# A change to a kernel

A Trainium2 kernel in Tile. Each change is traced through the code before it is run; then its result is given, and at the end why.

## The inputs

From the reference program:

~~~python
D_MODEL = 1024
BATCH = 1
SEQ = 1024
DEPTH = 1
DEC_BATCH = 1
DEC_SEQ = 256
PAST_LEN = 128
F32 = jnp.float32
N_MIXERS = 4
EXPAND = 2
E_WIDTH = EXPAND * D_MODEL
NORM_EPS = 1e-6
CHUNK = 64
HG_DK = 128
HG_HEADS = E_WIDTH // HG_DK
HG_DV = E_WIDTH // HG_HEADS
HY_EMB = 33
HY_BANDS = (HY_EMB - 1) // 2
HY_FH = 64
HY_INNER = 2
HY_SHORT = 3
HY_FAST_DECAY = 0.3
HY_SLOW_DECAY = 1.5
HY_TARGET = 1e-2
HY_FILTER_SCALE = 0.05
RT_HEADS = 4
RT_QK = D_MODEL
RT_DK = RT_QK // RT_HEADS
RT_DV = E_WIDTH // RT_HEADS
RT_ROPE_BASE = 10000.0
LRU_CONV = 4
LRU_BLOCKS = 16
LRU_BS = E_WIDTH // LRU_BLOCKS
LRU_C = 8.0
N_HG = len(range(0, DEPTH, N_MIXERS))
N_HY = len(range(1, DEPTH, N_MIXERS))
N_RT = len(range(2, DEPTH, N_MIXERS))
N_LRU = len(range(3, DEPTH, N_MIXERS))
kernel_name = 'hybrid_bidir_interleaved_encoder'
~~~

The reference program's inputs, by name, type and shape:

~~~text
x_prompt: float32 [1, 1024, 1024]
x_sample: float32 [1, 256, 1024]
c_prompt: float32 [1, 1024]
c_sample: float32 [1, 1024]
ada_w: float32 [1, 1024, 3072]
ada_b: float32 [1, 3072]
norm_g: float32 [1, 1024]
final_g: float32 [1024]
hg_lb: float32 [2, 2048]
hg_w_in: float32 [1, 1024, 10240]
hg_norm_g: float32 [1, 128]
hg_w_out: float32 [1, 2048, 1024]
hy_w_in: float32 [0, 1024, 8192]
hy_b_in: float32 [0, 8192]
hy_conv_w: float32 [0, 3, 6144]
hy_conv_b: float32 [0, 6144]
hy_f_w1: float32 [0, 33, 64]
hy_f_b1: float32 [0, 64]
hy_f_w2: float32 [0, 2, 64, 64]
hy_f_b2: float32 [0, 2, 64]
hy_f_wout: float32 [0, 64, 4096]
hy_f_freq: float32 [0, 64]
hy_skip: float32 [0, 2048]
hy_w_out: float32 [0, 2048, 1024]
rt_w_in: float32 [0, 1024, 6144]
rt_gn_g: float32 [0, 2048]
rt_w_out: float32 [0, 2048, 1024]
lru_w_in: float32 [0, 1024, 4096]
lru_conv_w: float32 [0, 4, 2048]
lru_conv_b: float32 [0, 2048]
lru_gate_w: float32 [0, 2, 2, 16, 128, 128]
lru_gate_b: float32 [0, 2, 2, 2048]
lru_lambda: float32 [0, 2, 2048]
lru_w_out: float32 [0, 2048, 1024]
~~~

## The kernel

This version passes the check below.

~~~python
import itertools
from contextlib import ExitStack
import concourse.bass as bass
import concourse.tile as tile
from concourse import bass_utils, mybir
from concourse.masks import make_identity
from concourse._compat import with_exitstack
F32 = mybir.dt.float32
F32R = mybir.dt.float32r
BF16 = mybir.dt.bfloat16
U32 = mybir.dt.uint32
AF = mybir.ActivationFunctionType
ALU = mybir.AluOpType
PE = mybir.EngineType.PE
PSUM = bass.MemoryType.PSUM
DRAM = bass.MemoryType.DRAM
P = 128
D = 1024
KT = D // P
E = 2048
NH = 16
TP = 1024
TS = 256
T = TP + TS
NT = T // P
C = 64
EPS = 1e-6
SEGS = ((0, 512), (512, 512), (1024, 256))
HP = 400
LAG = (2.0, 7.0)
PACE = (1.3, 0.98)
LAG_LAST = 3.0
PACE_LAST = 0.8
PACE_TAIL = 0.9
LEAD = 5
FIRST = (0, 8)
LAST = (7, 9)
@with_exitstack
def kernel_body(
    ctx: ExitStack,
    tc: tile.TileContext,
    x_prompt: bass.AP,
    x_sample: bass.AP,
    c_prompt: bass.AP,
    c_sample: bass.AP,
    ada_w: bass.AP,
    ada_b: bass.AP,
    norm_g: bass.AP,
    final_g: bass.AP,
    hg_lb: bass.AP,
    hg_w_in: bass.AP,
    hg_norm_g: bass.AP,
    hg_w_out: bass.AP,
    y_prompt: bass.AP,
    y_sample: bass.AP,
):
    nc = tc.nc
    pe, act, dve, pool, sp = nc.tensor, nc.scalar, nc.vector, nc.gpsimd, nc.sync
    w_in = hg_w_in[0].rearrange("(k p) n -> p k n", p=P)
    xs = [x_prompt[0, j * P:(j + 1) * P, :] for j in range(TP // P)] + \
         [x_sample[0, j * P:(j + 1) * P, :] for j in range(TS // P)]
    ys = [y_prompt[0, j * P:(j + 1) * P, :] for j in range(TP // P)] + \
         [y_sample[0, j * P:(j + 1) * P, :] for j in range(TS // P)]
    const = ctx.enter_context(tc.tile_pool(name="const", bufs=1))
    dram = ctx.enter_context(tc.tile_pool(name="dram", bufs=1, space=DRAM))
    ps = ctx.enter_context(tc.tile_pool(name="ps", bufs=1, space=PSUM))
    u_dram = dram.tile([P, NH - 1, T], F32, name="u_dram")
    u_last = dram.tile([P, 1, T], F32, name="u_last")
    gate_dram = dram.tile([2, D], F32, name="gate_dram")
    def pj_bank(name):
        return ps.tile([P, 512], F32, tag="pj", bufs=3, name=name)
    def tu_bank(name):
        return ps.tile([P, 512], F32, tag="tu", bufs=2, name=name)
    ident = const.tile([P, P], F32, name="ident")
    make_identity(nc, ident)
    eps_t = const.tile([P, 1], F32, name="eps_t")
    pool.memset(eps_t, EPS)
    ones_r = const.tile([P, P], F32R, name="ones_r")
    dve.memset(ones_r.bitcast(F32), 1.0 / P)
    lbT = const.tile([P, 2 * NH + 1], F32, name="lbT")
    f_scale = const.tile([P, NH], F32, name="f_scale")
    f_bias = const.tile([P, NH], F32, name="f_bias")
    k_bias = const.tile([P, NH], F32, name="k_bias")
    k_scale = const.tile([P, NH], F32, name="k_scale")
    ng_half = const.tile([P, 1], F32, name="ng_half")
    mod = const.tile([P, 2 * KT, 2], F32, name="mod")
    csT = const.tile([P, KT, 32], F32, name="csT")
    wp = tc.alloc_tile_pool(name="wp", bufs=1, side="right")
    hpool = tc.alloc_tile_pool(name="hpool", bufs=1, side="right")
    h_hi = [hpool.tile([P, KT, sl], F32R, name=f"h_hi{i}") for i, (_, sl) in enumerate(SEGS)]
    h_lo = [hpool.tile([P, KT, sl], F32R, name=f"h_lo{i}") for i, (_, sl) in enumerate(SEGS)]
    def load_w(src, name):
        raw = wp.tile([P, 1024], F32, tag="raw", bufs=2, name=f"{name}_r")
        a, b = src.shape[1], src.shape[2]
        sp.dma_start(raw.rearrange("p (a b) -> p a b", a=a), src)
        hi = wp.tile([P, 1024], F32R, tag="whi", bufs=3, name=f"{name}_h")
        lo = wp.tile([P, 1024], F32R, tag="wlo", bufs=3, name=f"{name}_l")
        act.copy(hi, raw)
        pool.tensor_tensor(lo, raw, hi.bitcast(F32), ALU.subtract)
        return (hi.rearrange("p (a b) -> p a b", a=a), lo.rearrange("p (a b) -> p a b", a=a))
    order = []
    for e in range(NH):
        order += [("q", e), ("ff", e)]
        if e % 2 == 0:
            order.append(("v", e))
        order += [("fb", e), ("z", e)]
    col = {"q": 0, "ff": E, "fb": 2 * E, "z": 4 * E}
    ready = {}
    def fetch(i):
        if i >= len(order):
            return
        kind, e = order[i]
        if kind == "v":
            ready[i] = [load_w(w_in[:, 4 * j:4 * j + 4, 3 * E + e * P:3 * E + (e + 2) * P],
                               f"wv{e}_{j}") for j in range(2)]
        else:
            c = col[kind] + e * P
            ready[i] = load_w(w_in[:, :, c:c + P], f"w{kind}{e}")
    p0 = tc.alloc_tile_pool(name="p0", bufs=1)
    crow = p0.tile([2, D], F32, name="crow")
    sp.dma_start(crow[0:1], c_prompt)
    sp.dma_start(crow[1:2], c_sample)
    aws = []
    for k in range(KT):
        aw = p0.tile([P, 2 * D], F32, tag="aw", bufs=4, name=f"aw{k}")
        sp.dma_start(aw, ada_w[0, k * P:(k + 1) * P, :2 * D])
        aws.append(aw)
        if k == 0:
            lbrow = p0.tile([2 * NH + 1, P], F32, name="lbrow")
            sp.dma_start(lbrow[:2 * NH], hg_lb.rearrange("l (h p) -> (l h) p", p=P))
            sp.dma_start(lbrow[2 * NH:], hg_norm_g)
            abn = p0.tile([24, P], F32, name="abn")
            sp.dma_start(abn[:16], ada_b[0, :2 * D].rearrange("(a p) -> a p", p=P))
            sp.dma_start(abn[16:], norm_g.rearrange("o (a p) -> (o a) p", p=P))
    pool.memset(csT, 0.0)
    cs_ps = tu_bank("cs_ps")
    for k in range(KT):
        pe.transpose(cs_ps[:, 2 * k:2 * k + 2], crow[:, k * P:(k + 1) * P], ident[:2, :2])
    act.activation(csT[:, :, 0:2], cs_ps[:, :2 * KT].rearrange("p (k c) -> p k c", c=2), AF.Silu)
    lb_ps = tu_bank("lb_ps")
    pe.transpose(lb_ps[:, :2 * NH + 1], lbrow, ident[:2 * NH + 1, :2 * NH + 1])
    pe.transpose(lb_ps[:, 64:88], abn, ident[:24, :24])
    dve.tensor_copy(lbT, lb_ps[:, :2 * NH + 1])
    abT = p0.tile([P, 24, 1], F32, name="abT")
    dve.tensor_copy(abT, lb_ps[:, 64:88].unsqueeze(2))
    mod_acc = pj_bank("mod_acc")
    for k in range(KT):
        for j in range(4):
            pe.matmul(mod_acc[32 * j:32 * j + 32, :], csT[:, k, :], aws[k][:, j * 512:(j + 1) * 512],
                      start=k == 0, stop=k == KT - 1)
    mrow = p0.tile([P, 512], F32, name="mrow")
    dve.tensor_copy(mrow, mod_acc)
    mod_ps = tu_bank("mod_ps")
    for c in range(4):
        pe.transpose(mod_ps[:, c * P:(c + 1) * P], mrow[:, c * P:(c + 1) * P], ident)
    mod4 = mod.rearrange("p (j c) r -> p c j r", c=4)
    dve.tensor_copy(mod4, mod_ps.rearrange("p (c j r) -> p c j r", c=4, r=32)[:, :, :, 0:2])
    dve.tensor_tensor(mod, mod, abT[:, :16].broadcast_to([P, 16, 2]), ALU.add)
    dve.tensor_scalar_add(mod[:, KT:], mod[:, KT:], 1.0)
    dve.tensor_tensor(mod[:, KT:], mod[:, KT:], abT[:, 16:].broadcast_to([P, KT, 2]), ALU.mult)
    xp_bank = itertools.cycle((("sc", 2), ("sc", 2), ("tu", 2), ("tu", 2), ("ob", 1)))
    def load_x(si):
        s0, sl = SEGS[si]
        grp = 0 if s0 < TP else 1
        xt = []
        for j in range(s0 // P, (s0 + sl) // P):
            xj = p0.tile([P, D], F32, tag="xj", bufs=7, name=f"xj{j}")
            sp.dma_start(xj, xs[j])
            sq = p0.tile([P, D], F32, tag="sq", bufs=1, name=f"sq{j}")
            ssum = p0.tile([P, 1], F32, tag="ssum", bufs=4, name=f"ssum{j}")
            act.activation(sq, xj, AF.Square, accum_out=ssum)
            rst = p0.tile([P, 1], F32, tag="rst", bufs=4, name=f"rst{j}")
            act.activation(rst, ssum, AF.Sqrt, bias=eps_t, scale=1.0 / D)
            dve.reciprocal(rst, rst)
            dve.tensor_scalar_mul(xj, xj, rst)
            xt.append(xj)
        for k in range(KT):
            tag, bufs = next(xp_bank)
            xp = ps.tile([P, 512], F32, tag=tag, bufs=bufs, name=f"xp{si}_{k}")
            for i, xj in enumerate(xt):
                pe.transpose(xp[:, i * P:(i + 1) * P], xj[:, k * P:(k + 1) * P], ident)
            hv = p0.tile([P, 512], F32, tag="hv", bufs=3, name=f"hv{si}_{k}")
            act.activation(hv[:, :sl], xp[:, :sl], AF.Identity,
                           bias=mod[:, k, grp:grp + 1], scale=mod[:, KT + k, grp:grp + 1])
            hi = h_hi[si][:, k, :]
            dve.tensor_copy(hi, hv[:, :sl])
            (dve if k % 2 else pool).tensor_tensor(h_lo[si][:, k, :], hv[:, :sl],
                                                   hi.bitcast(F32), ALU.subtract)
    for si in range(3):
        load_x(si)
        if si < 2:
            fetch(si)
    def gate_rows():
        aws, acc = {}, []
        def load(k):
            aws[k] = wp.tile([P, 1024], F32, tag="raw", bufs=2, name=f"awg{k}")
            sp.dma_start(aws[k], ada_w[0, k * P:(k + 1) * P, 2 * D:])
        def step(k):
            if k == 0:
                acc.append(pj_bank("gacc"))
            for j in range(4):
                pe.matmul(acc[0][32 * j:32 * j + 32, :256], csT[:, k, :], aws[k][:, j * 256:(j + 1) * 256],
                          start=k == 0, stop=k == KT - 1)
            if k < KT - 1:
                load(k + 1)
                return
            grow = pp.tile([P, 512], F32, tag="kt", bufs=2, name="grow")
            gb_ = grow[:, 256:]
            dve.memset(gb_, 0.0)
            for j in range(4):
                for c in range(2):
                    sp.dma_start(gb_[32 * j + c:32 * j + c + 1],
                                 ada_b[:, 2 * D + j * 256:2 * D + (j + 1) * 256])
            dve.tensor_tensor(grow[:, :256], gb_, acc[0][:, :256], ALU.add)
            for j in range(4):
                sp.dma_start(gate_dram[:, j * 256:(j + 1) * 256], grow[32 * j:32 * j + 2, :256])
        load(0)
        return [lambda k=k: step(k) for k in range(KT)]
    e0 = p0.tile([P, NH], F32, name="e0")
    e1 = p0.tile([P, NH], F32, name="e1")
    mx = p0.tile([P, NH], F32, name="mx")
    dve.tensor_tensor(mx, lbT[:, :NH], lbT[:, NH:2 * NH], ALU.max)
    dve.tensor_tensor(e0, lbT[:, :NH], mx, ALU.subtract)
    dve.tensor_tensor(e1, lbT[:, NH:2 * NH], mx, ALU.subtract)
    act.activation(e0, e0, AF.Exp)
    act.activation(e1, e1, AF.Exp)
    dve.tensor_tensor(e1, e1, e0, ALU.add)
    dve.reciprocal(e1, e1)
    dve.tensor_tensor(e0, e0, e1, ALU.mult)
    dve.tensor_scalar(f_scale, e0, -0.5, 0.5, ALU.mult, ALU.add)
    dve.tensor_tensor(f_bias, e0, f_scale, ALU.add)
    dve.tensor_scalar_mul(k_bias, f_scale, 0.5)
    dve.tensor_scalar_mul(k_scale, f_scale, -0.5)
    dve.tensor_scalar_mul(ng_half, lbT[:, 2 * NH:2 * NH + 1], 0.5)
    p0.release()
    pp = tc.alloc_tile_pool(name="pp", bufs=1)
    reset = pp.tile([P, 512], BF16, name="reset")
    pool.memset(reset, 1.0)
    pool.memset(reset.rearrange("p (n c) -> p n c", c=C)[:, :, 0:1], 0.0)
    m_fw = pp.tile([P, P], F32, name="m_fw")
    m_bw = pp.tile([P, P], F32, name="m_bw")
    pool.memset(m_fw, 1.0)
    pool.memset(m_bw, 1.0)
    pool.affine_select(m_fw, m_fw, pattern=[[1, P]], compare_op=ALU.is_ge, fill=0.0,
                       base=0, channel_multiplier=-1)
    pool.affine_select(m_bw, m_bw, pattern=[[-1, P]], compare_op=ALU.is_ge, fill=0.0,
                       base=0, channel_multiplier=1)
    a_bw = pp.tile([P, 4, P], F32, name="a_bw")
    pool.memset(a_bw, 0.0)
    def t4(tag, bufs, name, si, dt=F32):
        w = SEGS[si][1]
        return pp.tile([P, w], dt, tag=f"{tag}_{w}", bufs=bufs[0] if w == 512 else bufs[1], name=name)
    def chunks(t):
        return t.rearrange("p (n c) -> p n c", c=C)
    def halves(t):
        return t.rearrange("p (n a c) -> p n a c", a=2, c=C)
    v_t, g_t, k_t, q_t, z_t = {}, {}, {}, {}, {}
    f_t, dec_t, a_t, s_t = {}, {}, {}, {}
    def evac_gate(d):
        def f(e, si, acc):
            g = t4("g", (6, 3), f"g{e}_{d}_{si}", si)
            ins = act.activation(g, acc, AF.Tanh, scale=0.5)
            k = t4("k", (3, 2), f"k{e}_{d}_{si}", si)
            pool.tensor_scalar(k, g, k_scale[:, e:e + 1], k_bias[:, e:e + 1], ALU.mult, ALU.add)
            g_t[e, d, si], k_t[e, d, si] = g, k
            return ins
        return f
    def evac_silu(tag, dst):
        def f(e, si, acc):
            t = t4(tag, (3, 1) if tag == "q" else (2, 1), f"{tag}{e}_{si}", si)
            ins = act.activation(t, acc, AF.Tanh, scale=0.5)
            dve.scalar_tensor_tensor(t, t, 1.0, acc, ALU.add, ALU.mult)
            dst[e, si] = t
            return ins
        return f
    evac = {"q": evac_silu("q", q_t), "z": evac_silu("z", z_t), "ff": evac_gate(0), "fb": evac_gate(1)}
    seg_order = {"q": (0, 1, 2), "z": (1, 0, 2), "ff": (0, 1, 2), "fb": (1, 0, 2)}
    def project(kind, e, w, segs):
        hi, lo = w
        for si in segs:
            s0, sl = SEGS[si]
            acc = pj_bank(f"p{kind}{e}_{si}")
            n = 0
            for k in range(KT):
                for a, h in ((hi, h_hi), (hi, h_lo), (lo, h_hi)):
                    pe.matmul(acc[:, :sl], a[:, k, :], h[si][:, k, :],
                              start=n == 0, stop=n == 3 * KT - 1)
                    n += 1
                if k == KT - 1:
                    with tc.high_priority(offset=HP):
                        last = evac[kind](e, si, acc[:, :sl])
                yield 0.65 * sl / 512
        if kind in ("ff", "fb") and (len(segs) == 3 or segs == (2,)):
            with tc.issue_after(last.ins):
                gates(e, 0 if kind == "ff" else 1)
    def project_v(e, w):
        for t in range(NT):
            acc = pj_bank(f"pv{e}_{t}")
            si = min(t // 4, 2)
            c = slice(t * P - SEGS[si][0], (t + 1) * P - SEGS[si][0])
            n = 0
            for k in range(KT):
                hi, lo = w[k // 4]
                for h, a in ((h_hi, hi), (h_hi, lo), (h_lo, hi)):
                    pe.matmul(acc[:, :2 * P], h[si][:, k, c], a[:, k % 4, :],
                              start=n == 0, stop=n == 3 * KT - 1)
                    n += 1
                if k == KT - 1:
                    with tc.high_priority(offset=HP):
                        v = pp.tile([P, 2 * P], F32, tag="v", bufs=11, name=f"vt{e}_{t}")
                        dve.tensor_copy(v, acc[:, :2 * P])
                        v_t[e, t] = v[:, :P]
                        v_t[e + 1, t] = v[:, P:]
                yield 0.33
    def gates(e, d):
        for si in seg_order["ff" if d == 0 else "fb"]:
            g = g_t[e, d, si]
            act.activation(g, g, AF.Ln, bias=f_bias[:, e:e + 1], scale=f_scale[:, e:e + 1])
        mid, last = (32, 63) if d == 0 else (31, 0)
        ca, cb = (0, 1) if d == 0 else (1, 0)
        for si in seg_order["ff" if d == 0 else "fb"]:
            s0, sl = SEGS[si]
            nb, nch = sl // P, sl // C
            g, k, q = g_t[e, d, si], k_t.pop((e, d, si)), q_t[e, si]
            gs = g if d == 0 else g[:, ::-1]
            dve.tensor_tensor_scan(gs, reset[:, :sl], gs, 0.0, ALU.mult, ALU.add)
            qe = t4("qe", (2, 2), f"qe{e}_{d}_{si}", si)
            ke = t4("ke", (2, 2), f"ke{e}_{d}_{si}", si)
            ku = t4("ku", (2, 2), f"ku{e}_{d}_{si}", si)
            xx = t4("xx", (2, 2), f"xx{e}_{d}_{si}", si)
            g3 = chunks(g)
            dve.tensor_tensor(chunks(qe), g3, g3[:, :, mid:mid + 1].broadcast_to([P, nch, C]), ALU.subtract)
            dve.tensor_tensor(chunks(ku), g3[:, :, last:last + 1].broadcast_to([P, nch, C]), g3, ALU.subtract)
            act.activation(ke, qe, AF.Exp, scale=-1.0)
            act.activation(qe, qe, AF.Exp)
            act.activation(ku, ku, AF.Exp)
            act.activation(g, g, AF.Exp)
            g4, q4, k4, u4, x4 = (halves(t) for t in (g, q, k, ku, xx))
            dec = pp.tile([P, nb, 2, 1], F32, tag="dec", bufs=4, name=f"dec{e}_{d}_{si}")
            dve.tensor_copy(dec, g4[:, :, :, last:last + 1])
            ds_ = pp.tile([P, nb], F32, tag="decs", bufs=8, name=f"decs{e}_{d}_{si}")
            dve.tensor_tensor(ds_, dec[:, :, 0, 0], dec[:, :, 1, 0], ALU.mult)
            dec_t[e, d, si] = ds_
            dve.tensor_tensor(ke, ke, k, ALU.mult)
            dve.tensor_tensor(qe, qe, q, ALU.mult)
            dve.tensor_tensor(x4[:, :, ca], u4[:, :, ca], k4[:, :, ca], ALU.mult)
            dve.tensor_tensor(u4[:, :, cb], u4[:, :, cb], k4[:, :, cb], ALU.mult)
            pool.tensor_tensor(u4[:, :, ca], x4[:, :, ca], dec[:, :, cb].broadcast_to([P, nb, C]), ALU.mult)
            dve.tensor_tensor(x4[:, :, cb], g4[:, :, cb], q4[:, :, cb], ALU.mult)
            dve.tensor_tensor(g4[:, :, ca], g4[:, :, ca], q4[:, :, ca], ALU.mult)
            pool.tensor_tensor(g4[:, :, cb], x4[:, :, cb], dec[:, :, ca].broadcast_to([P, nb, C]), ALU.mult)
            f_t[e, d, si] = (qe, ke, ku, x4)
    def attention(e):
        kts = {}
        def used(d, si):
            b0 = SEGS[si][0] // P
            return [(b, b - b0) for b in range(b0, b0 + SEGS[si][1] // P) if b not in (LAST, FIRST)[d]]
        def keys(d, si):
            ku = f_t[e, d, si][2]
            bl = used(d, si)
            tp = tu_bank(f"kt{e}_{d}_{si}")
            for b, i in bl:
                c = slice(i * P, (i + 1) * P)
                pe.transpose(tp[:, c], ku[:, c], ident)
            kt = pp.tile([P, 512], F32, tag="kt", bufs=2, name=f"kts{e}_{d}_{si}")
            c = slice(bl[0][1] * P, (bl[-1][1] + 1) * P)
            dve.tensor_copy(kt[:, c], tp[:, c])
            kts[d, si] = kt
        def states(d, si):
            kt = kts[d, si]
            bl = used(d, si)
            up = tu_bank(f"up{e}_{d}_{si}")
            for b, i in bl if d == 0 else bl[::-1]:
                c = slice(i * P, (i + 1) * P)
                pe.matmul(up[:, c], kt[:, c], v_t[e, b], start=True, stop=True)
            for b, i in bl if d == 0 else bl[::-1]:
                c = slice(i * P, (i + 1) * P)
                s = pp.tile([P, P], F32, tag=f"s{d}", bufs=8, name=f"s{e}_{d}_{b}")
                if b in (FIRST, LAST)[d]:
                    dve.tensor_copy(s, up[:, c])
                else:
                    dve.scalar_tensor_tensor(s, s_t[d, b], dec_t[e, d, si][:, i:i + 1], up[:, c],
                                             ALU.mult, ALU.add)
                s_t[d, b + (1, -1)[d]] = s
        def scores(d, si):
            qe, ke, _, x4 = f_t[e, d, si]
            nb = SEGS[si][1] // P
            ca, cb = (0, 1) if d == 0 else (1, 0)
            sps = ps.tile([P, 4, P], F32, tag="sc", bufs=2, name=f"sc{e}_{d}_{si}")
            for i in range(nb):
                for c in range(2):
                    o = i * P + c * C
                    pe.matmul(sps[c * C:(c + 1) * C, i, c * C:(c + 1) * C],
                              ke[:, o:o + C], qe[:, o:o + C], start=True, stop=True)
                pe.matmul(sps[ca * C:(ca + 1) * C, i, cb * C:(cb + 1) * C],
                          x4[:, i, ca], x4[:, i, cb], start=True, stop=True)
            mshape = [P, nb, P]
            if d == 0:
                dve.memset(sps[32:64, :nb, 0:32], 0.0)
                dve.memset(sps[64:128, :nb, 0:64], 0.0)
                dve.memset(sps[96:128, :nb, 64:96], 0.0)
                a_t[si] = t4("aa", (2, 1), f"aa{e}_{si}", si)
                pool.memset(a_t[si], 0.0)
                dve.copy_predicated(a_t[si].rearrange("p (n c) -> p n c", c=P),
                                    m_fw.bitcast(U32).unsqueeze(1).broadcast_to(mshape), sps[:, :nb])
            else:
                dve.memset(sps[0:32, :nb, 32:64], 0.0)
                dve.memset(sps[0:64, :nb, 64:128], 0.0)
                dve.memset(sps[64:96, :nb, 96:128], 0.0)
                dve.copy_predicated(a_bw[:, :nb], m_bw.bitcast(U32).unsqueeze(1).broadcast_to(mshape),
                                    sps[:, :nb])
                pool.tensor_tensor(a_t[si].rearrange("p (n c) -> p n c", c=P),
                                   a_t[si].rearrange("p (n c) -> p n c", c=P), a_bw[:, :nb], ALU.add)
        obs, mss = {}, {}
        def out(b):
            si = min(b // 4, 2)
            s0, sl = SEGS[si]
            i = b - s0 // P
            if i == 0:
                obs[si] = ps.tile([P, 512], F32, tag="ob", bufs=1, name=f"ob{e}_{si}")
            ob = obs[si]
            c = slice(i * P, (i + 1) * P)
            ops = [(v_t[e, b], a_t[si][:, c])]
            if b not in FIRST:
                ops.append((s_t[0, b], g_t[e, 0, si][:, c]))
            if b not in LAST:
                ops.append((s_t[1, b], g_t[e, 1, si][:, c]))
            for n, (l, r) in enumerate(ops):
                pe.matmul(ob[:, c], l, r, start=n == 0, stop=n == len(ops) - 1)
            if (i + 1) * P == sl:
                sq = t4("qe", (2, 2), f"sq{e}_{si}", si)
                act.activation(sq, ob[:, :sl], AF.Square)
                sh = t4("ku", (2, 2), f"sh{e}_{si}", si, F32R)
                slo = t4("ke", (2, 2), f"sl{e}_{si}", si, F32R)
                dve.tensor_copy(sh, sq)
                dve.tensor_tensor(slo, sq, sh.bitcast(F32), ALU.subtract)
                u = t4("xx", (2, 2), f"u{e}_{si}", si)
                dve.scalar_tensor_tensor(u, ob[:, :sl], ng_half, z_t[e, si], ALU.mult, ALU.mult)
                mss[si] = (sh, slo, u, sq)
        def norm(si):
            s0, sl = SEGS[si]
            sh, slo, u, rs = mss[si]
            ms = tu_bank(f"ms{e}_{si}")
            pe.matmul(ms[:, :sl], ones_r, sh, start=True, stop=False)
            pe.matmul(ms[:, :sl], ones_r, slo, start=False, stop=True)
            act.activation(rs, ms[:, :sl], AF.Ln, bias=eps_t)
            act.activation(rs, rs, AF.Exp, scale=-0.5)
            dve.tensor_tensor(u, u, rs, ALU.mult)
            dst = u_dram[:, e, s0:s0 + sl] if e < NH - 1 else u_last[:, 0, s0:s0 + sl]
            sp.dma_start(dst, u)
        return [lambda f=f, a=a: f(*a) for f, a in (
            (keys, (0, 0)), (scores, (0, 0)), (keys, (0, 1)), (scores, (0, 1)), (states, (0, 0)),
            (keys, (0, 2)), (states, (0, 1)), (scores, (0, 2)), (states, (0, 2)),
            (keys, (1, 1)), (scores, (1, 1)), (keys, (1, 0)), (states, (1, 1)), (scores, (1, 0)),
            (out, (4,)), (out, (5,)), (out, (6,)), (out, (7,)), (keys, (1, 2)), (states, (1, 0)),
            (scores, (1, 2)), (out, (0,)), (norm, (1,)), (out, (1,)), (out, (2,)), (out, (3,)),
            (states, (1, 2)), (out, (8,)), (norm, (0,)), (out, (9,)))], lambda: norm(2)
    def pace_of(e):
        return PACE_LAST if e == NH - 1 else PACE[e % 2]
    def piece(todo):
        with tc.high_priority(offset=HP):
            todo.pop(0)()
    HALF = NH // 2
    wo_h, wo_l, ub, y_acc = {}, {}, {}, {}
    def load_wo(pl, e):
        wo_h[e] = pl.tile([P, D], F32R, name=f"wo_h{e}")
        wo_l[e] = pl.tile([P, D], F32R, name=f"wo_l{e}")
        raw = pa.tile([P, D], F32, tag="wraw", bufs=2, name=f"wo{e}_r")
        sp.dma_start(raw, hg_w_out[0, e * P:(e + 1) * P, :])
        act.copy(wo_h[e], raw)
        (pool if e % 3 == 2 else dve).tensor_tensor(wo_l[e], raw, wo_h[e].bitcast(F32), ALU.subtract)
    def load_u(j, half):
        pl, bufs = (pb, 2) if half else (pa, 3)
        ur = pa.tile([P, HALF, P], F32, tag="ur", bufs=3, name=f"ur{j}_{half}")
        uh = pl.tile([P, HALF, P], F32R, tag="uh", bufs=bufs, name=f"uh{j}_{half}")
        ul = pl.tile([P, HALF, P], F32R, tag="ul", bufs=bufs, name=f"ul{j}_{half}")
        c = slice(j * P, (j + 1) * P)
        if half:
            sp.dma_start(ur[:, :HALF - 1], u_dram[:, HALF:, c])
            sp.dma_start(ur[:, HALF - 1:], u_last[:, :, c])
        else:
            sp.dma_start(ur, u_dram[:, :HALF, c])
        act.copy(uh, ur)
        dve.tensor_tensor(ul, ur, uh.bitcast(F32), ALU.subtract)
        ub[j, half] = (uh, ul)
    y_tags = ("pj", "pj", "pj", "sc", "sc", "ob", "tu", "tu")
    y_bufs = {"pj": 3, "tu": 2, "sc": 2, "ob": 1}
    def y_bank(j, n):
        if (j, n) not in y_acc:
            tag = y_tags[(2 * j + n) % 8]
            y_acc[j, n] = ps.tile([P, 512], F32, tag=tag, bufs=y_bufs[tag], name=f"y{j}_{n}")
        return y_acc[j, n]
    def y_mm(j, ns, e):
        uh, ul = ub[j, e // HALF]
        for u, w, first, last in ((uh, wo_h, True, False), (uh, wo_l, False, False), (ul, wo_h, False, True)):
            for n in ns:
                pe.matmul(y_bank(j, n), u[:, e % HALF, :], w[e][:, n * 512:(n + 1) * 512],
                          start=first and e == 0, stop=last and e == NH - 1)
    def y_ahead():
        for e in range(HALF):
            for j, n in ((0, 0), (0, 1), (1, 0)):
                y_mm(j, (n,), e)
                yield 0.65
    with tc.manual_schedule(engines={PE}):
        todo, held, extra = [], None, []
        credit, credit2, owner = 0.0, 0.0, 0
        for i, (kind, e) in enumerate(order):
            if i == 0:
                continue
            w = ready.pop(i)
            if i == 1:
                wq = ready.pop(0)
                gen = itertools.chain(*[project(kd, 0, ww, (si,)) for si in range(3)
                                        for kd, ww in (("q", wq), ("ff", w))])
            elif kind == "v":
                gen = project_v(e, w)
            else:
                gen = project(kind, e, w, seg_order[kind])
            fetch(i + 1)
            if (kind, e) == ("q", 1):
                extra = gate_rows()
            pace = pace_of(owner)
            for dt in gen:
                credit += dt
                credit2 += dt
                if todo and credit >= pace:
                    piece(todo)
                    credit -= pace
                if extra and credit2 >= 4.0:
                    extra.pop(0)()
                    credit2 = 0.0
            if kind == "fb":
                while todo:
                    piece(todo)
                todo, late = attention(e)
                if held:
                    todo.insert(3, held)
                held = late
                owner = e
                credit = pace_of(e) - (LAG_LAST if e == NH - 1 else LAG[e % 2])
        hpool.release()
        wp.release()
        pa = tc.alloc_tile_pool(name="pa", bufs=1, side="right", reuse_waits="tile")
        load_u(0, 0)
        load_wo(pa, 0)
        load_wo(pa, 1)
        load_u(1, 0)
        for e in range(2, HALF):
            load_wo(pa, e)
        load_u(2, 0)
        todo.append(held)
        for _ in range(LEAD):
            piece(todo)
        credit = 0.0
        for dt in y_ahead():
            credit += dt
            if todo and credit >= PACE_TAIL:
                piece(todo)
                credit -= PACE_TAIL
        while todo:
            piece(todo)
        pp.release()
        pb = tc.alloc_tile_pool(name="pb", bufs=1, reuse_waits="tile")
        for e in range(HALF, NH):
            load_wo(pb, e)
        load_u(0, 1)
        load_u(1, 1)
        fg = pb.tile([P, D], F32, name="fg")
        sp.dma_start(fg, final_g.partition_broadcast(P))
        gb = pb.tile([P, D], F32, name="gb")
        for e in range(HALF):
            y_mm(1, (1,), e)
        for e in range(HALF):
            y_mm(2, (0, 1), e)
        for j in range(NT):
            if j in FIRST:
                sp.dma_start(gb, gate_dram[FIRST.index(j), :].partition_broadcast(P))
            xj = pa.tile([P, D], F32, tag="wraw", bufs=2, name=f"xj2_{j}")
            sp.dma_start(xj, xs[j])
            if j + 3 < NT:
                load_u(j + 3, 0)
            if j < NT - 1:
                for e in range(HALF if j < 3 else 0, NH):
                    y_mm(j, (0, 1), e)
            else:
                for n in range(2):
                    for e in range(NH):
                        y_mm(j, (n,), e)
            if j + 2 < NT:
                load_u(j + 2, 1)
            yt = pb.tile([P, D], F32, tag="yt", bufs=1, name=f"yt{j}")
            ssum = pb.tile([P, 2], F32, tag="ssum2", bufs=2, name=f"ssum2_{j}")
            for n in range(2):
                c = slice(n * 512, (n + 1) * 512)
                dve.tensor_tensor(yt[:, c], y_bank(j, n), gb[:, c], ALU.mult)
                dve.tensor_tensor(yt[:, c], yt[:, c], xj[:, c], ALU.add)
                act.activation(y_bank(j, n), yt[:, c], AF.Square, accum_out=ssum[:, n:n + 1])
            rst = pb.tile([P, 1], F32, tag="rst2", bufs=2, name=f"rst2_{j}")
            dve.tensor_tensor(rst, ssum[:, 0:1], ssum[:, 1:2], ALU.add)
            act.activation(rst, rst, AF.Sqrt, bias=eps_t, scale=1.0 / D)
            dve.reciprocal(rst, rst)
            for n in range(2):
                c = slice(n * 512, (n + 1) * 512)
                dve.scalar_tensor_tensor(yt[:, c], yt[:, c], rst, fg[:, c], ALU.mult, ALU.mult)
                sp.dma_start(ys[j][:, c], yt[:, c])
        pb.release()
        pa.release()
_INS = ['x_prompt', 'x_sample', 'c_prompt', 'c_sample', 'ada_w', 'ada_b', 'norm_g', 'final_g',
        'hg_lb', 'hg_w_in', 'hg_norm_g', 'hg_w_out']
_OUTS = [((1, TP, D), 'float32'), ((1, TS, D), 'float32')]
def kernel(**inputs):
    import numpy as _np
    import concourse.bacc as _bacc
    import concourse.tile as _tile
    from concourse import mybir as _mybir
    from concourse.bass_utils import run_bass_kernel_spmd as _run
    nc = _bacc.Bacc("TRN2", target_bir_lowering=False, num_devices=1)
    arrays, args = {}, []
    for name in _INS:
        a = _np.ascontiguousarray(inputs[name])
        arrays[f"in_{name}_dram"] = a
        args.append(nc.dram_tensor(f"in_{name}_dram", a.shape, _mybir.dt.from_np(a.dtype), kind="ExternalInput").ap())
    for i, (shape, dtype) in enumerate(_OUTS):
        dt = _mybir.dt.from_np(_np.dtype(dtype))
        args.append(nc.dram_tensor(f"out_{i}_dram", shape, dt, kind="ExternalOutput").ap())
    with _tile.TileContext(nc) as tc:
        kernel_body(tc, *args)
    r = _run(nc, [arrays], core_ids=[0])
    return tuple(r.results[0][f"out_{i}_dram"] for i in range(len(_OUTS)))
~~~

## The check

Each version is built for the chip and then run in the instruction-level simulator with its race detector on. The run must end, and the outputs must be finite and agree with the reference within bounds. A version can fail by a data race, a semaphore race, a deadlock, NaN or inf, wrong values, a read of memory that it has not written, or a refusal by the build. The simulator fills memory that was never written with NaN and refuses most reads of bytes that still belong to an earlier tile. Tile gives a tile its slot at its first write; tiles of one tag take their slots in the order in which the code first writes them, while other ready work may be reordered; a deadlock over slots is found when the kernel is built.

## Change 1, to the kernel above

~~~diff
--- before.py
+++ after.py
@@ -7,7 +7,7 @@
 from concourse._compat import with_exitstack
 F32 = mybir.dt.float32
 F32R = mybir.dt.float32r
-BF16 = mybir.dt.bfloat16
+U8 = mybir.dt.uint8
 U32 = mybir.dt.uint32
 AF = mybir.ActivationFunctionType
 ALU = mybir.AluOpType
@@ -27,8 +27,8 @@
 EPS = 1e-6
 SEGS = ((0, 512), (512, 512), (1024, 256))
 HP = 400
-LAG = (2.0, 7.0)
-PACE = (1.3, 0.98)
+LAG = (1.0,1.0)
+PACE = (1.2,1.2)
 LAG_LAST = 3.0
 PACE_LAST = 0.8
 PACE_TAIL = 0.9
@@ -84,7 +84,7 @@
     k_scale = const.tile([P, NH], F32, name="k_scale")
     ng_half = const.tile([P, 1], F32, name="ng_half")
     mod = const.tile([P, 2 * KT, 2], F32, name="mod")
-    csT = const.tile([P, KT, 32], F32, name="csT")
+    csT = const.tile([P, KT, 2], F32, name="csT")
     wp = tc.alloc_tile_pool(name="wp", bufs=1, side="right")
     hpool = tc.alloc_tile_pool(name="hpool", bufs=1, side="right")
     h_hi = [hpool.tile([P, KT, sl], F32R, name=f"h_hi{i}") for i, (_, sl) in enumerate(SEGS)]
@@ -100,10 +100,10 @@
         return (hi.rearrange("p (a b) -> p a b", a=a), lo.rearrange("p (a b) -> p a b", a=a))
     order = []
     for e in range(NH):
-        order += [("q", e), ("ff", e)]
         if e % 2 == 0:
-            order.append(("v", e))
-        order += [("fb", e), ("z", e)]
+            order += [("q", e), ("ff", e), ("v", e), ("fb", e), ("z", e)]
+        else:
+            order += [("ff", e), ("q", e), ("fb", e), ("z", e)]
     col = {"q": 0, "ff": E, "fb": 2 * E, "z": 4 * E}
     ready = {}
     def fetch(i):
@@ -132,11 +132,10 @@
             abn = p0.tile([24, P], F32, name="abn")
             sp.dma_start(abn[:16], ada_b[0, :2 * D].rearrange("(a p) -> a p", p=P))
             sp.dma_start(abn[16:], norm_g.rearrange("o (a p) -> (o a) p", p=P))
-    pool.memset(csT, 0.0)
     cs_ps = tu_bank("cs_ps")
     for k in range(KT):
         pe.transpose(cs_ps[:, 2 * k:2 * k + 2], crow[:, k * P:(k + 1) * P], ident[:2, :2])
-    act.activation(csT[:, :, 0:2], cs_ps[:, :2 * KT].rearrange("p (k c) -> p k c", c=2), AF.Silu)
+    act.activation(csT, cs_ps[:, :2 * KT].rearrange("p (k c) -> p k c", c=2), AF.Silu)
     lb_ps = tu_bank("lb_ps")
     pe.transpose(lb_ps[:, :2 * NH + 1], lbrow, ident[:2 * NH + 1, :2 * NH + 1])
     pe.transpose(lb_ps[:, 64:88], abn, ident[:24, :24])
@@ -144,9 +143,10 @@
     abT = p0.tile([P, 24, 1], F32, name="abT")
     dve.tensor_copy(abT, lb_ps[:, 64:88].unsqueeze(2))
     mod_acc = pj_bank("mod_acc")
+    dve.memset(mod_acc, 0.0)
     for k in range(KT):
         for j in range(4):
-            pe.matmul(mod_acc[32 * j:32 * j + 32, :], csT[:, k, :], aws[k][:, j * 512:(j + 1) * 512],
+            pe.matmul(mod_acc[32 * j:32 * j + 2, :], csT[:, k, :], aws[k][:, j * 512:(j + 1) * 512],
                       start=k == 0, stop=k == KT - 1)
     mrow = p0.tile([P, 512], F32, name="mrow")
     dve.tensor_copy(mrow, mod_acc)
@@ -199,7 +199,7 @@
             if k == 0:
                 acc.append(pj_bank("gacc"))
             for j in range(4):
-                pe.matmul(acc[0][32 * j:32 * j + 32, :256], csT[:, k, :], aws[k][:, j * 256:(j + 1) * 256],
+                pe.matmul(acc[0][32 * j:32 * j + 2, :256], csT[:, k, :], aws[k][:, j * 256:(j + 1) * 256],
                           start=k == 0, stop=k == KT - 1)
             if k < KT - 1:
                 load(k + 1)
@@ -211,8 +211,9 @@
                 for c in range(2):
                     sp.dma_start(gb_[32 * j + c:32 * j + c + 1],
                                  ada_b[:, 2 * D + j * 256:2 * D + (j + 1) * 256])
-            dve.tensor_tensor(grow[:, :256], gb_, acc[0][:, :256], ALU.add)
             for j in range(4):
+                r = slice(32 * j, 32 * j + 2)
+                dve.tensor_tensor(grow[r, :256], gb_[r], acc[0][r, :256], ALU.add)
                 sp.dma_start(gate_dram[:, j * 256:(j + 1) * 256], grow[32 * j:32 * j + 2, :256])
         load(0)
         return [lambda k=k: step(k) for k in range(KT)]
@@ -234,9 +235,9 @@
     dve.tensor_scalar_mul(ng_half, lbT[:, 2 * NH:2 * NH + 1], 0.5)
     p0.release()
     pp = tc.alloc_tile_pool(name="pp", bufs=1)
-    reset = pp.tile([P, 512], BF16, name="reset")
-    pool.memset(reset, 1.0)
-    pool.memset(reset.rearrange("p (n c) -> p n c", c=C)[:, :, 0:1], 0.0)
+    reset = pp.tile([P, 512], U8, name="reset")
+    pool.memset(reset, 1)
+    pool.memset(reset.rearrange("p (n c) -> p n c", c=C)[:, :, 0:1], 0)
     m_fw = pp.tile([P, P], F32, name="m_fw")
     m_bw = pp.tile([P, P], F32, name="m_bw")
     pool.memset(m_fw, 1.0)
@@ -267,7 +268,7 @@
         return f
     def evac_silu(tag, dst):
         def f(e, si, acc):
-            t = t4(tag, (3, 1) if tag == "q" else (2, 1), f"{tag}{e}_{si}", si)
+            t = t4(tag, (3, 1) if tag == "q" else (3, 1), f"{tag}{e}_{si}", si)
             ins = act.activation(t, acc, AF.Tanh, scale=0.5)
             dve.scalar_tensor_tensor(t, t, 1.0, acc, ALU.add, ALU.mult)
             dst[e, si] = t
@@ -290,6 +291,8 @@
                     with tc.high_priority(offset=HP):
                         last = evac[kind](e, si, acc[:, :sl])
                 yield 0.65 * sl / 512
+            if kind == "q" and (e, 0, si) in f_t:
+                queries(e, 0, si)
         if kind in ("ff", "fb") and (len(segs) == 3 or segs == (2,)):
             with tc.issue_after(last.ins):
                 gates(e, 0 if kind == "ff" else 1)
@@ -307,7 +310,7 @@
                     n += 1
                 if k == KT - 1:
                     with tc.high_priority(offset=HP):
-                        v = pp.tile([P, 2 * P], F32, tag="v", bufs=11, name=f"vt{e}_{t}")
+                        v = pp.tile([P, 2 * P], F32, tag="v", bufs=10, name=f"vt{e}_{t}")
                         dve.tensor_copy(v, acc[:, :2 * P])
                         v_t[e, t] = v[:, :P]
                         v_t[e + 1, t] = v[:, P:]
@@ -321,13 +324,13 @@
         for si in seg_order["ff" if d == 0 else "fb"]:
             s0, sl = SEGS[si]
             nb, nch = sl // P, sl // C
-            g, k, q = g_t[e, d, si], k_t.pop((e, d, si)), q_t[e, si]
+            g, k = g_t[e, d, si], k_t.pop((e, d, si))
             gs = g if d == 0 else g[:, ::-1]
             dve.tensor_tensor_scan(gs, reset[:, :sl], gs, 0.0, ALU.mult, ALU.add)
-            qe = t4("qe", (2, 2), f"qe{e}_{d}_{si}", si)
-            ke = t4("ke", (2, 2), f"ke{e}_{d}_{si}", si)
-            ku = t4("ku", (2, 2), f"ku{e}_{d}_{si}", si)
-            xx = t4("xx", (2, 2), f"xx{e}_{d}_{si}", si)
+            qe = t4("qe", (2, 1), f"qe{e}_{d}_{si}", si)
+            ke = t4("ke", (2, 1), f"ke{e}_{d}_{si}", si)
+            ku = t4("ku", (2, 1), f"ku{e}_{d}_{si}", si)
+            xx = t4("xx", (2, 1), f"xx{e}_{d}_{si}", si)
             g3 = chunks(g)
             dve.tensor_tensor(chunks(qe), g3, g3[:, :, mid:mid + 1].broadcast_to([P, nch, C]), ALU.subtract)
             dve.tensor_tensor(chunks(ku), g3[:, :, last:last + 1].broadcast_to([P, nch, C]), g3, ALU.subtract)
@@ -335,21 +338,29 @@
             act.activation(qe, qe, AF.Exp)
             act.activation(ku, ku, AF.Exp)
             act.activation(g, g, AF.Exp)
-            g4, q4, k4, u4, x4 = (halves(t) for t in (g, q, k, ku, xx))
+            g4, k4, u4, x4 = (halves(t) for t in (g, k, ku, xx))
             dec = pp.tile([P, nb, 2, 1], F32, tag="dec", bufs=4, name=f"dec{e}_{d}_{si}")
             dve.tensor_copy(dec, g4[:, :, :, last:last + 1])
             ds_ = pp.tile([P, nb], F32, tag="decs", bufs=8, name=f"decs{e}_{d}_{si}")
             dve.tensor_tensor(ds_, dec[:, :, 0, 0], dec[:, :, 1, 0], ALU.mult)
             dec_t[e, d, si] = ds_
+            dve.tensor_tensor(x4[:, :, ca], u4[:, :, ca], k4[:, :, ca], ALU.mult)
+            pool.tensor_tensor(u4[:, :, ca], x4[:, :, ca], dec[:, :, cb].broadcast_to([P, nb, C]), ALU.mult)
+            dve.tensor_tensor(u4[:, :, cb], u4[:, :, cb], k4[:, :, cb], ALU.mult)
             dve.tensor_tensor(ke, ke, k, ALU.mult)
-            dve.tensor_tensor(qe, qe, q, ALU.mult)
-            dve.tensor_tensor(x4[:, :, ca], u4[:, :, ca], k4[:, :, ca], ALU.mult)
-            dve.tensor_tensor(u4[:, :, cb], u4[:, :, cb], k4[:, :, cb], ALU.mult)
-            pool.tensor_tensor(u4[:, :, ca], x4[:, :, ca], dec[:, :, cb].broadcast_to([P, nb, C]), ALU.mult)
-            dve.tensor_tensor(x4[:, :, cb], g4[:, :, cb], q4[:, :, cb], ALU.mult)
-            dve.tensor_tensor(g4[:, :, ca], g4[:, :, ca], q4[:, :, ca], ALU.mult)
-            pool.tensor_tensor(g4[:, :, cb], x4[:, :, cb], dec[:, :, ca].broadcast_to([P, nb, C]), ALU.mult)
-            f_t[e, d, si] = (qe, ke, ku, x4)
+            f_t[e, d, si] = (qe, ke, ku, x4, dec)
+            if (e, si) in q_t:
+                queries(e, d, si)
+    def queries(e, d, si):
+        nb = SEGS[si][1] // P
+        ca, cb = (0, 1) if d == 0 else (1, 0)
+        qe, _, _, x4, dec = f_t[e, d, si]
+        q, g4 = q_t[e, si], halves(g_t[e, d, si])
+        q4 = halves(q)
+        dve.tensor_tensor(x4[:, :, cb], g4[:, :, cb], q4[:, :, cb], ALU.mult)
+        pool.tensor_tensor(g4[:, :, cb], x4[:, :, cb], dec[:, :, ca].broadcast_to([P, nb, C]), ALU.mult)
+        dve.tensor_tensor(g4[:, :, ca], g4[:, :, ca], q4[:, :, ca], ALU.mult)
+        dve.tensor_tensor(qe, qe, q, ALU.mult)
     def attention(e):
         kts = {}
         def used(d, si):
@@ -383,7 +394,7 @@
                                              ALU.mult, ALU.add)
                 s_t[d, b + (1, -1)[d]] = s
         def scores(d, si):
-            qe, ke, _, x4 = f_t[e, d, si]
+            qe, ke, _, x4, _ = f_t[e, d, si]
             nb = SEGS[si][1] // P
             ca, cb = (0, 1) if d == 0 else (1, 0)
             sps = ps.tile([P, 4, P], F32, tag="sc", bufs=2, name=f"sc{e}_{d}_{si}")
@@ -428,15 +439,15 @@
             for n, (l, r) in enumerate(ops):
                 pe.matmul(ob[:, c], l, r, start=n == 0, stop=n == len(ops) - 1)
             if (i + 1) * P == sl:
-                sq = t4("qe", (2, 2), f"sq{e}_{si}", si)
-                act.activation(sq, ob[:, :sl], AF.Square)
-                sh = t4("ku", (2, 2), f"sh{e}_{si}", si, F32R)
-                slo = t4("ke", (2, 2), f"sl{e}_{si}", si, F32R)
-                dve.tensor_copy(sh, sq)
-                dve.tensor_tensor(slo, sq, sh.bitcast(F32), ALU.subtract)
-                u = t4("xx", (2, 2), f"u{e}_{si}", si)
-                dve.scalar_tensor_tensor(u, ob[:, :sl], ng_half, z_t[e, si], ALU.mult, ALU.mult)
-                mss[si] = (sh, slo, u, sq)
+                rs = pp.tile([P, 512], F32, tag="rs", bufs=1, name=f"rs{e}_{si}")[:, :sl]
+                sh = pp.tile([P, 512], F32R, tag="sh", bufs=1, name=f"sh{e}_{si}")[:, :sl]
+                sl_ = pp.tile([P, 512], F32R, tag="sl", bufs=1, name=f"sl{e}_{si}")[:, :sl]
+                u = z_t.pop((e, si))
+                act.activation(rs, ob[:, :sl], AF.Square)
+                dve.tensor_copy(sh, rs)
+                dve.tensor_tensor(sl_, rs, sh.bitcast(F32), ALU.subtract)
+                dve.scalar_tensor_tensor(u, ob[:, :sl], ng_half, u, ALU.mult, ALU.mult)
+                mss[si] = (sh, sl_, u, rs)
         def norm(si):
             s0, sl = SEGS[si]
             sh, slo, u, rs = mss[si]
@@ -445,7 +456,7 @@
             pe.matmul(ms[:, :sl], ones_r, slo, start=False, stop=True)
             act.activation(rs, ms[:, :sl], AF.Ln, bias=eps_t)
             act.activation(rs, rs, AF.Exp, scale=-0.5)
-            dve.tensor_tensor(u, u, rs, ALU.mult)
+            pool.tensor_tensor(u, u, rs, ALU.mult)
             dst = u_dram[:, e, s0:s0 + sl] if e < NH - 1 else u_last[:, 0, s0:s0 + sl]
             sp.dma_start(dst, u)
         return [lambda f=f, a=a: f(*a) for f, a in (
@@ -517,7 +528,7 @@
             else:
                 gen = project(kind, e, w, seg_order[kind])
             fetch(i + 1)
-            if (kind, e) == ("q", 1):
+            if (kind, e) == ("ff", 1):
                 extra = gate_rows()
             pace = pace_of(owner)
             for dt in gen:
~~~

### Trace

1. The diff in order.
- `BF16` goes, `U8` comes; `reset` becomes a uint8 tile with integer memsets.
- `LAG`, `PACE`: when attention pieces enter the PE stream.
- `csT` becomes [P,8,2] and its memset goes. `mod_acc` gets a DVE memset, and the matmuls write 2 rows per quadrant instead of 32. `gacc` likewise, with the bias add split into four 2-row adds.
- `order`: odd heads run ff, q, fb, z. `gate_rows` starts at ("ff", 1).
- Tags: z_512 2→3; v 11→10; qe/ke/ku/xx_256 2→1; new rs, sh, sl with one 2 KiB slot each.
- `gates` loses the q work to `queries`; `f_t` carries `dec` as a fifth item.
- `out` and `norm`: `u` is the z tile in place, and the final multiply moves to Pool.

2. `reset`. `BF16` had one use, the old `reset`. The scan reads `reset[:, :sl]` as data0 with fp32 data1. The Trainium skill's Vector engine page says stream elements are converted to fp32 inside, so 0 and 1 are exact. Pool writes all 512 ones first, then every 64th zero. Closed.

3. `csT` and `mod_acc`. `act.activation(csT, ...)` writes all 16 columns, so no byte lacks a writer. `dve.tensor_copy(mrow, mod_acc)` reads 128 rows. Who writes rows 2..31 of each quadrant? `dve.memset(mod_acc, 0.0)` does, and the matmuls leave their data alone: `start` clears bits, not data. The four j groups sit in different quadrants, which are independent zero regions. The transposes therefore see finite numbers, and `mod4` takes only r = 0:2. Output starts 0, 32, 64, 96 with 2 columns are legal column tiles.

4. `gacc` has no memset. Its reads are now `acc[0][r, :256]` with r = 32j..32j+1, exactly the rows written. `gb_[r]` is memset and then filled by DMA; the store reads the same rows of `grow`. Each add has one PSUM input. Closed.

5. Who sets `q_t[e, si]` before `queries`? Even head: q comes first, so the test `(e, 0, si) in f_t` is false during q; at the end of ff `(e, si) in q_t` holds and `gates` calls `queries`. Head 0 chains segments, and `gates` fires on `segs == (2,)`, after q's third segment. Odd head 1: `gates(1,0)` finds no q, stores `f_t`; `project("q",1)` then calls `queries(1,0,si)` inside the si loop after each evacuation. fb follows with q present. Each (e,d,si) is served exactly once, before `attention(e)` is built.

6. Arithmetic order. `dec` is copied from exp(g) before `queries` changes g. x4[cb] = g[cb]·q, g[cb] = x4[cb]·dec[ca], g[ca] *= q, qe *= q: the old products. u4[ca] is read into x4[ca] before Pool overwrites it. The reordered lines touch separate halves. Closed.

7. Piece timing. The list has 30 pieces, 31 with the held norm. Credit starts at 1.2 − 1.0 = 0.2, so piece n lands near 1.0 + 1.2(n−1), and the 31st near 37. A projection costs 0.65·8·2.5 = 13 units. Before fb of the next head there are z, ff, q (39), or z, q, ff (39) and then v. So all pieces of head e but its own held norm(2) precede fb(e+1) and v(e+2) on PE.

8. v with 10 slots: can v(2) stall PE with its slots held by head 1's `out`? v(2) starts 39 units after fb(1), and the last `out` is issued by 37. All ten slots get released by earlier PE work. Closed by the order above.

9. The single 256 slots. qe{e}_1_2 waits for qe{e}_0_2, released by scores(0,2), the ninth piece with held, near 10.6. Nothing ahead of that piece on PE needs gates(e,1,2): scores(1,2) is later. ku waits for keys(0,2), earlier still. qe{e+1}_0_2 waits for scores(1,2), piece 22, near 26.2, while gates of an odd head is written at 26. A short wait results, but PE's next work is q, whose evacuation needs only a q slot. q{e}_2 is freed by `queries(e,1,2)`, reached after scores(0,2). No cycle.

10. g and k. g_512 has 6 slots; head e holds 4, ff of e+1 takes 2, and fb of e+1 needs `out(7)` of e, issued before. k is read only in `gates`, not in `queries`, so an odd head's k does not wait for q. `dec` has 4 slots: an odd head holds three through q, and fb needs them back after `queries(e,0,*)`, which precede it. Closed.

11. rs, sh, sl with one slot. Writers in order: out(7), out(3), out(9). norm(1) is listed before out(3), norm(0) before out(9), and norm(2) is inserted at index 3 of the next list, well before its out(7). For head 15 `todo.append(held)` puts it last, with no writer after. Closed.

12. z as u. z{e}_2 has one slot, freed by the DMA of norm(2) of e−1: the fourth piece, near 4.6, while z's third segment ends at 13. PE has the norm matmuls ahead of it. z_512 frees through norm(1) and norm(0) before fb(e+1). Pool's operands `u` and `rs` are both in SBUF. The in-place multiply is elementwise at equal addresses.

13. `gate_rows` from ("ff", 1): steps come every 4.55 units, the eighth near 32.5 after z(0), when head 0's pieces are done, so `grow` finds a kt slot. The last `gacc` read comes before fb's third segment needs the third pj bank.

14. Space in bytes per partition. hpool 81920, wp 32768. pp before about 93440; change −512 (reset) −4096 (256 slots) +2048 (z) −1024 (v) +6144 (rs, sh, sl) = +2560, so 96000, about 96128 with decs padded to 32. const about 1696 with csT at 64. Total 212512 against about 208 KiB (about 212,800): about 300 spare. It fits under that padding, but narrowly. The tail pools hold no changed tile.

15. Weighing. No fault was found. The riskiest new access is the early `gates` of odd heads without q, closed by `if kind == "q" and (e, 0, si) in f_t`; the thinnest margin is space. The forecast is a pass, with a refusal for space as the chief remaining risk.

Verdict before the run: it passes the check (chance of passing: 85 in 100).

### Result

The version passed the check.

## Why change 1 passed

A near version deadlocked:

~~~text
DeadlockException: Deadlock detected!
Tile aa1_2_2244 (needed by I-2245, InstMemset from kernel.py::413) is waiting for a slot of tag 'aa_256' of pool 'pp' (bufs=1); all of that tag's slots are held by aa0_2_1375.
Tile aa2_0_3144 (needed by I-3145, InstMemset from kernel.py::413) is waiting for a slot of tag 'aa_512' of pool 'pp' (bufs=2); all of that tag's slots are held by aa1_0_2116, aa1_1_2167.
Tile sq0_0_1770 (needed by I-1771, InstActivation from kernel.py::442) is waiting for a slot of tag 'qe_512' of pool 'pp' (bufs=2); all of that tag's slots are held by qe1_0_0_1604, qe1_0_1_1623.
[cut]
~~~

From that version to this one (the hunks that bear on the fault; 10 others are left out):

~~~diff
--- before.py
+++ after.py
@@ -28,6 +28,6 @@
 SEGS = ((0, 512), (512, 512), (1024, 256))
 HP = 400
-LAG = (2.0,7.0)
-PACE = (1.3,0.98)
+LAG = (1.0,1.0)
+PACE = (1.2,1.2)
 LAG_LAST = 3.0
 PACE_LAST = 0.8
@@ -439,13 +440,13 @@
                 pe.matmul(ob[:, c], l, r, start=n == 0, stop=n == len(ops) - 1)
             if (i + 1) * P == sl:
-                sq = t4("qe", (2, 2), f"sq{e}_{si}", si)
-                act.activation(sq, ob[:, :sl], AF.Square)
-                sh = t4("ku", (2, 2), f"sh{e}_{si}", si, F32R)
-                slo = t4("ke", (2, 2), f"sl{e}_{si}", si, F32R)
-                dve.tensor_copy(sh, sq)
-                dve.tensor_tensor(slo, sq, sh.bitcast(F32), ALU.subtract)
-                u = t4("xx", (2, 2), f"u{e}_{si}", si)
-                dve.scalar_tensor_tensor(u, ob[:, :sl], ng_half, z_t[e, si], ALU.mult, ALU.mult)
-                mss[si] = (sh, slo, u, sq)
+                rs = pp.tile([P, 512], F32, tag="rs", bufs=1, name=f"rs{e}_{si}")[:, :sl]
+                sh = pp.tile([P, 512], F32R, tag="sh", bufs=1, name=f"sh{e}_{si}")[:, :sl]
+                sl_ = pp.tile([P, 512], F32R, tag="sl", bufs=1, name=f"sl{e}_{si}")[:, :sl]
+                u = z_t.pop((e, si))
+                act.activation(rs, ob[:, :sl], AF.Square)
+                dve.tensor_copy(sh, rs)
+                dve.tensor_tensor(sl_, rs, sh.bitcast(F32), ALU.subtract)
+                dve.scalar_tensor_tensor(u, ob[:, :sl], ng_half, u, ALU.mult, ALU.mult)
+                mss[si] = (sh, sl_, u, rs)
         def norm(si):
             s0, sl = SEGS[si]
~~~

The fragile place is the odd head's early `gates`. The order `[("ff", e), ("q", e), ...]` makes `gates(1,0)` run 26 units after fb(0), while head 0's pieces are still being issued.

In the near version out(3) took `sq = t4("qe", (2, 2), ...)`. Its pace, 2.0 + 1.3(n−1), gives 19 pieces by 26, so out(7), the 18th, is past but out(3), the 26th at 34.5, is not. The near version's `order` is not printed, but the numbers in the message, 1604 and 1623 against 1770, show that `qe1_0_0` and `qe1_0_1` precede `sq0_0` in tag order. They are freed only by head 1's scores, which stand later on PE than head 0's norm(0), which needs `sq0_0`. The message names exactly this pair; its two `aa` waits are likely consequences.

The passing pace, 1.0 + 1.2(n−1), still puts out(3) at 31, after 26, so pacing alone does not cure it. `rs = pp.tile([P, 512], F32, tag="rs", bufs=1, ...)`, with tags `sh` and `sl` and `u = z_t.pop((e, si))`, takes the out tiles off the gate tags. norm(1), the 23rd piece, frees `rs` before out(3); norm(0) frees it before out(9).

The first kernel wrote `sq` on tag `qe` safely: with q before ff, its gates came at 39, after 34.5. The rule, slots in written order, comes from the stated check; the message shows it.

On a chip. No chip run of this version is shown, and a pass in the simulator leaves that open.

The trace in hindsight. The forecast was right. Steps 9 and 11 decide it: the `qe`, `ke`, `ku` and `xx` tiles of an odd head's early gates wait only on scores and keys of the previous head, and `rs`, `sh`, `sl` are each freed by a norm before the next writer; step 12 covers `u` on the z tile. Recounted, 26, 26.2, 37, 32.5 and 212512 bytes hold. The trace did not name the danger that the separate tags remove, and step 15 put the risk on the early `gates` running without q and on space instead. The pass settles step 14's doubt: the build found space.

To carry over. When a producer is moved earlier in the written order, list every other tile on its slot tags and check whether a tile now written later is needed on PE before the work that frees the early ones.
